# A change to a kernel

A Trainium2 kernel in raw Bass. Each change is traced through the code before it is run; then its result is given, and at the end why.

## The inputs

From the reference program:

~~~python
D_MODEL = 1024
BATCH = 1
SEQ = 256
DEPTH = 1
D_RNN = 1344
RNN_BLOCKS = 16
RNN_BLOCK_W = D_RNN // RNN_BLOCKS
RNN_CONV_W = 4
LRU_C = 8.0
N_HEADS = 16
N_KV = 4
HEAD_DIM = 64
GROUP = N_HEADS // N_KV
CMP_LEN = 32
CMP_STRIDE = 16
CMP_HIDDEN = 128
SEL_LEN = 64
N_SELECT = 16
WINDOW = 512
Q_BLOCK = 64
D_FF = 3 * D_MODEL
FFN_CONV_W = 3
EPS = 1e-6
NEG = -1e30
FORCE = 1e6
N_ATTN_HEADS = D_MODEL // (2 * HEAD_DIM)
N_GMLP_GROUPS = D_MODEL // (2 * HEAD_DIM)
ATTN_WIDTH = N_ATTN_HEADS * HEAD_DIM
GMLP_WIDTH = N_GMLP_GROUPS * HEAD_DIM
MIX_WIDTH = ATTN_WIDTH + GMLP_WIDTH
IN_PROJ_WIDTH = 3 * ATTN_WIDTH + 2 * GMLP_WIDTH
MOBA_BLOCK = 256
MOBA_TOPK = 3
Q_CHUNK = 128
GMLP_CHUNK = 128
ROPE_THETA = 10000.0
FFN_HIDDEN = -(-(8 * D_MODEL) // (3 * 256)) * 256
DEEPNORM_ALPHA = (2 * DEPTH) ** 0.25
DEEPNORM_BETA = (8 * DEPTH) ** -0.25
LN_EPS = 1e-5
RMS_EPS = 1e-6
NEG_INF = -1e30
_drawn_inputs = setup_inputs
def setup_inputs(seed=0):
    out = dict(first_inputs(seed))
    for name, value in second_inputs(seed + 1).items():
        if name != "x":
            out[name + "_2"] = value
    return out
def setup_inputs(seed=0):
    import zlib
    import numpy as np
    out = dict(_drawn_inputs(seed))
    spreads = {}
    factors = {'norm1_g': 5.643,
     'rg_b_a': 21.36,
     'rg_b_x': 8.0,
     'q_norm_g': 8.0,
     'k_cmp_norm_g': 127.148,
     'k_slc_norm_g': 8.0,
     'k_win_norm_g': 8.0,
     'cmp_pe_k': 8.0,
     'cmp_pe_v': 19.032,
     'norm2_g': 11.162,
     'ffn_conv_b': 10.908,
     'gmlp_ln_g_2': 200.0,
     'gmlp_ln_b_2': 200.0,
     'ln1_b_2': 2.772,
     'ln2_b_2': 2.9,
     'rnn_conv_b': 3.199,
     'attn_out_g_2': 64.0,
     'gmlp_out_g_2': 64.0,
     'b_spatial_2': 64.0}
    for name, (base, spread) in spreads.items():
        noise = np.random.default_rng([zlib.crc32(name.encode()), seed]).standard_normal(out[name].shape)
        drawn = base * np.exp(spread * noise) if base else spread * noise
        out[name] = jnp.asarray(drawn.astype(out[name].dtype))
    for name, factor in factors.items():
        out[name] = (out[name] * factor).astype(out[name].dtype)
    return out
~~~

## The kernel

This version passes the check below. Parts that the changes do not touch are left out, as marked.

~~~python
import numpy as np
import concourse.bass as bass
from concourse import mybir
from contextlib import ExitStack
F32 = mybir.dt.float32
F32R = mybir.dt.float32r
ACT = mybir.ActivationFunctionType
ALU = mybir.AluOpType
AX = mybir.AxisListType.X
P = 128
TOK = 256
NT = TOK // P
DM = 1024
KD = DM // P
# ... lines 15 to 17 left out
NA = 12
RB = D_RNN // 16
RG = 3
RG_TILES = (2, 3, 2, 2, 2)
RG_AT = tuple(sum(RG_TILES[:g]) for g in range(len(RG_TILES) + 1))
RG_OF = [(g, t) for g, n in enumerate(RG_TILES) for t in range(n)]
GATE_TILE = RG_AT[RG_TILES.index(3)] + 2
# ... lines 25 to 27 left out
HB = RB // 2
# ... lines 29 to 31 left out
NKV = 4
CMP_STRIDE = 16
NC = 15
CP = 16
# ... lines 36 to 39 left out
N_UP = 3 * DM // P
N_UP2 = 2816 // P
ALPHA = 2 ** 0.25
AW = 512
CHUNK = 2048
NRAW = 2
NSLOT = 3
# ... lines 47 to 50 left out
def rnn_rows(g):
    n = RG_TILES[g]
    first = RB * (RG_AT[g] + g)
# ... lines 54 to 94 left out
CHUNKS = chunk_list()
NCH = len(CHUNKS)
AT = {(kind, i): c for c, (kind, i, _, _) in enumerate(CHUNKS)}
OFFS = [sum(P * w for _, _, w, _ in CHUNKS[:c]) for c in range(NCH + 1)]
W0 = AT[("rnn", GATE_TILE)]
# ... lines 100 to 102 left out
SPLIT_NO = [sum(1 for x in CHUNKS[:c] if x[3]) for c in range(NCH)]
PLAIN = [c for c in range(NCH) if not CHUNKS[c][3]]
LOAD_ORDER = sorted(range(NCH), key=lambda c: c + (0 if CHUNKS[c][3] else 1.5))
def arrival_slots():
    last, uses, out = [None] * (NRAW + 3), [0] * (NRAW + 3), {}
    for c, (kind, i, _, is_split) in enumerate(CHUNKS):
        if not is_split:
            continue
        third = kind in ("wo", "up", "dn") or kind == "ro" and i >= 1 or kind == "in2" and i < 3
        slots = list(range(NRAW)) + [NRAW] * third + [NRAW + 1] * (kind in ("up2", "dn2"))
        slots += [NRAW + 2] * (kind == "kv")
        slot = min(slots, key=lambda n: -1 if last[n] is None else last[n])
        out[c] = (slot, last[slot], uses[slot])
        last[slot] = SPLIT_NO[c]
# ... lines 117 to 132 left out
    _n += _w
NCONST = _n
SPLIT_AHEAD = AT[("ri", 0)]
SIDE_FIRST = (AT[("q", 0)], AT[("q", 1)])
RG_LOG_A, RG_A, RG_SQUARES, RG_ROOTS, RG_INPUT, RG_SCAN = 0, 1, 2, 2, 3, 4
SUMS_FIRST = (("wo", 3), ("dn", N_UP // 2 - 1), ("in2", 9), ("wo2", 2))
# ... lines 139 to 145 stand in the diff
    g, n = divmod(u, 3)
    return g, int(n > 0), max(n - 1, 0)
def unit_at(w):
    return UNIT_WINDOWS.index(w) if w in UNIT_WINDOWS else None
def head_at(i):
    return 2 * (i % 2) + i // 2
def rg_group(w, step):
    if step >= 2 and W0 + w - step + 1 == AT["ri", 0]:
        return 0
    kind, g, _, _ = CHUNKS[max(0, W0 + w - step)]
# ... lines 156 to 158 left out
    for c, (kind, i, _, _) in enumerate(CHUNKS):
        if kind in kinds_by_reader:
# ... lines 161 to 169 left out
T0_NO = {}
for _c, (_kind, _i, _, _) in enumerate(CHUNKS):
    if (_kind in ("kv", "q", "wo", "in2") and _i % 2 or _kind == "wo2" and _i % 2 == 0
            or _kind == "dn" and _i == N_UP // 2 - 1 or _kind == "dn2" and _i == N_UP2 // 2 - 1):
        T0_NO[_c] = len(T0_NO)
# ... lines 175 to 180 left out
def two_block_program(nc, A_w, A_x, A_cols, A_consts, A_xt, A_g2, A_og, A_gln, A_ln1, A_ln2, A_ws, A_out):
    ctx = ExitStack()
    with ctx:
# ... lines 184 to 197 left out
        WH = put("WH", [P, NSLOT, CHUNK], F32R)
        WF = put("WF", [P, NSLOT, CHUNK], at=w_at)
        WL = put("WL", [P, NSLOT, CHUNK], F32R)
        a_at = top[0]
        AHL = put("AHL", [P, NA, 2, TOK], F32R)
        AH, AL = AHL[:, :, 0, :], AHL[:, :, 1, :]
# ... lines 204 to 212 left out
        def small(name, cols):
            off = st[0]
            st[0] += 4 * cols
            assert st[0] <= st_at + 2816
            return nc.alloc_sbuf_tensor_at(name, [P, cols], F32, offset=off, align_bytes=4)
# ... lines 218 to 249 left out
        ri2 = small("ri2", 16)
        ss1 = small("ss1", 4)
        ss1s = small("ss1s", 2)
        rs1 = small("rs1", 2)
        pmean = small("pmean", 16)
        zss = small("zss", 16)
# ... lines 256 to 262 stand in the diff
        ystd = small("ystd", 4)
        yeps = small("yeps", 1)
        junk = small("junk", 2)
        tmp = small("tmp", 69)
        XC = put("XC", [RP, 2, RG, TOK], at=pr)
        RGT = put("RGT", [RP, 2, RG, TOK], at=pr + 6144)
        TR = put("TR", [RP, RG, TOK], at=pr + 12288)
# ... lines 270 to 281 left out
        X0 = put("X0", [P, NT, DM], at=pr + 58368)
        XN = put("XN", [P, NT, DM], at=pr + 66560)
# ... lines 284 to 328 left out
        X3 = put("X3", [P, NT, DM], at=pr + 8192)
# ... lines 330 to 333 left out
        PS = ctx.enter_context(nc.psum_tensor("PS", [P, 8, 512], F32))
# ... lines 335 to 337 left out
        w_hi, w_lo, chunk_done, tile0_done, ri_part, y_gain, x_again, const_in = (sem(n) for n in (
            "w_hi", "w_lo", "chunk_done", "tile0_done", "ri_part", "y_gain", "x_again", "const_in"))
        fills_ready, rows_in, dg_ready, ws_in, out_done, act_own, dve_own = (sem(n) for n in (
            "fills_ready", "rows_in", "dg_ready", "ws_in", "out_done", "act_own", "dve_own"))
# ... lines 342 to 377 left out
        def wait_tile(eng, c, t):
            if t == 0:
                eng.wait_ge(tile0_done, T0_NO[c] + 1)
            else:
                eng.wait_ge(chunk_done, c + 1)
# ... lines 383 to 388 left out
        def wait_mb(eng, c, n=0):
# ... lines 390 to 392 left out
            else:
                eng.wait_ge(chunk_done, c + 1)
# ... lines 395 to 417 left out
        UP2_BANKS = (4, 6)
# ... lines 419 to 425 left out
        def _(eng):
            for c in LOAD_ORDER:
# ... lines 428 to 433 left out
                if CHUNKS[c][3]:
                    slot, before, _ = ARRIVAL[c]
                    if before is not None:
                        eng.wait_ge(w_lo, before + 1)
# ... lines 438 to 441 left out
                    if c == 0:
# ... lines 443 to 445 left out
                        rest = slice(KD + 4 * TOK, KD + KD * TOK)
                        eng.dma_start(XTG[:, rest], A_xt[:, rest]).then_inc(xt_in[2], 16)
# ... lines 448 to 452 left out
                else:
                    eng.wait_ge(chunk_done, c - NSLOT + 1)
                    eng.dma_start(plain(c), source).then_inc(plain_in[PLAIN.index(c) % 2], 16)
            pieces = ((0, 0, 512), (0, 512, DM), (1, 0, 512), (1, 512, 768), (1, 768, DM))
            for n, (t, lo, hi) in enumerate(pieces):
                eng.wait_ge(y_ln, 2 * NT + n + 1)
                eng.dma_start(A_out[t * P:(t + 1) * P, lo:hi], X3[:, t, lo:hi]).then_inc(out_done, 16)
            eng.wait_ge(out_done, 16 * len(pieces))
        @block.gpsimd
        def _(eng):
            own = [0]
            def link(ins):
                own[0] += 1
                ins.then_inc(pool_own, 1)
                eng.wait_ge(pool_own, own[0])
# ... lines 468 to 501 left out
            for t in range(NT):
                eng.wait_ge(rope_parts, t + 1)
                eng.tensor_tensor(RQK[:, 0, t, :], RT[:, t, 0, :], RT[:, t, 1, :], ALU.add).then_inc(roped, 1)
# ... lines 505 to 513 left out
        def _(eng):
            own = [0]
            def link(ins):
                own[0] += 1
                ins.then_inc(act_own, 1)
                eng.wait_ge(act_own, own[0])
            def split(c):
# ... lines 521 to 524 left out
                if c >= NSLOT:
                    eng.wait_ge(chunk_done, c - NSLOT + 1)
                eng.activation(WH[:, c % NSLOT, 0:CHUNKS[c][2]], raw(c), ACT.Copy).then_inc(w_hi, 1)
            def evict_hi(H, banks, done, hi, kps=range(4), first=0):
                for n, kp in enumerate(kps):
                    eng.wait_ge(done, first + n + 1)
# ... lines 531 to 547 left out
            def rg_first(G):
                eng.wait_ge(scan_ready, G + 1)
                eng.activation(AH[0:RP, RG_AT[G]:RG_AT[G + 1], :], XC[:, G % 2, 0:RG_TILES[G], :], ACT.Copy).then_inc(g_hi, 1)
# ... lines 551 to 561 left out
            def window(w):
                if w == 0:
# ... lines 564 to 570 left out
                    eng.activation(KSQ[0:NKV * CP, 0, 0:HD], PS[0:NKV * CP, 4, 0:HD], ACT.Square,
                                   accum_out=css[0:NKV * CP, :]).then_inc(kc_sq, 1)
# ... lines 573 to 633 left out
            def side(c):
# ... lines 635 to 651 left out
                if kind == "cmp":
                    eng.wait_ge(chunk_done, c + 1)
# ... lines 654 to 671 left out
                if kind == "w1":
                    if i == 0:
                        q_copy(0)
                    eng.wait_ge(chunk_done, c + 1)
# ... lines 676 to 712 left out
                if kind == "ro":
# ... lines 714 to 717 left out
                    if i in (0, 2):
                        part = slice(256 * i, 256 * i + 512)
                        eng.dma_start(X1[:, :, part], A_x.rearrange("(t p) d -> p t d", p=P)[:, :, part]).then_inc(x_again, 16)
# ... lines 721 to 726 left out
                if kind == "wo" and i % 2:
                    for t in range(NT):
                        n = i // 2
                        eng.wait_ge(x1_ready, NT * n + t + 1)
                        eng.activation(JK[:, 2 * n + t, :], X1[:, t, 512 * n:512 * n + 512], ACT.Square, scale=DM ** -0.5,
                                       accum_out=ss1[:, 2 * t + n:2 * t + n + 1]).then_inc(x1_sq, 1)
# ... lines 733 to 745 left out
                if kind == "dn" and i == N_UP // 2 - 1:
                    tile_hi(BH, XT_BANKS[3], xt3_done, xt3_hi, 0)
                    split(c + 2)
                    for a, b in ((LN1, A_ln1), (OGR, A_og), (GLN, A_gln)):
                        if a is LN1:
                            eng.wait_ge(chunk_done, c + 1)
# ... lines 752 to 827 left out
            def mr_squares(part):
                for t in range(NT):
                    eng.wait_ge(os_ready, NT * (1 - part) + t + 1)
                    eng.activation(ZQ[:, t, :], MR[:, t, AW * part:AW * part + AW], ACT.Square,
                                   accum_out=oss[:, 2 * part + t:2 * part + t + 1]).then_inc(os_ss, 1)
# ... lines 833 to 841 left out
            def norm_squares(n, t):
                j = NT * n + t
                eng.wait_ge(y_mean, j + 1)
                link(eng.activation(YJ[:, t, :], (X1 if n == 0 else X3)[:, t, :], ACT.Square, bias=ymean[:, j:j + 1],
                                    accum_out=yss[:, j:j + 1]))
# ... lines 847 to 851 left out
            def half_copy(c, n, bank):
                eng.wait_ge(chunk_done, c + 1)
# ... lines 854 to 868 left out
            def up_first(i):
                eng.wait_ge(up_prod, i + 1)
                if i >= NA:
                    eng.wait_ge(chunk_done, AT["dn", (i - NA) // 2] + 1)
                eng.activation(AH[:, i % NA, :], CG[:, i % 4, 0, :], ACT.Copy).then_inc(up_hi, 1)
# ... lines 874 to 878 left out
            def up2_first(i):
                eng.wait_ge(up_prod, N_UP + i + 1)
                if i >= NA:
                    eng.wait_ge(chunk_done, AT["dn2", (i - NA) // 2] + 1)
                eng.activation(AH[:, i % NA, :], SG[:, i % 4, :], ACT.Copy).then_inc(up_hi, 1)
            def gained_hi(k):
                eng.wait_ge(xt_in[min(k // 2, 2)], 16)
                eng.activation(CH[:, k, :], XT[:, k, :], ACT.Copy, scale=XTG[:, k:k + 1]).then_inc(xt_hi, 1)
            def first_high(k, arrived):
                eng.wait_ge(arrived, 16)
                part = slice(512 * (k % 4), 512 * (k % 4) + 512)
                eng.activation(WH[:, k // 4, part], raw(k // 4)[:, part], ACT.Copy)\
                   .then_inc(w_hi if k % 4 == 3 else w_part_hi, 1)
            def x_squares():
                for t in range(NT):
                    eng.wait_ge(x_in[t], 16)
                    eng.activation(XN[:, t, 0:512], X0[:, t, 0:512], ACT.Square, scale=DM ** -0.5,
                                   accum_out=ssx[:, 2 * t:2 * t + 1]).then_inc(x_sq, 1)
            head = KD + 2 * TOK
# ... lines 898 to 905 stand in the diff
            first_high(3, raw_in[ARRIVAL[0][0]])
            gained_hi(4)
            gained_hi(5)
            first_high(4, w1_in)
            first_high(5, w1_in)
            gained_hi(6)
            gained_hi(7)
            first_high(6, raw_in[ARRIVAL[1][0]])
            first_high(7, raw_in[ARRIVAL[1][0]])
            for c in range(NCH):
                if c == AT["cmp", 0]:
                    eng.wait_ge(const_in, 32)
                if rg_group(c - W0, RG_INPUT) == NG - 1:
# ... lines 919 to 921 left out
                if CHUNKS[c][:2] not in SUMS_FIRST and CHUNKS[c][0] != "ri" and c != W0 and c != UNIT_FIRST:
# ... lines 923 to 927 left out
                u = unit_at(c - W0)
                if u is not None:
# ... lines 930 to 936 left out
                if c >= W0:
                    window(c - W0)
# ... lines 939 to 941 left out
        def _(eng):
            own = [0]
            def link(ins):
                own[0] += 1
                ins.then_inc(dve_own, 1)
                eng.wait_ge(dve_own, own[0])
            def split(c):
# ... lines 949 to 952 left out
                eng.tensor_tensor(WL[:, c % NSLOT, 0:CHUNKS[c][2]], raw(c), f32(WH[:, c % NSLOT, 0:CHUNKS[c][2]]),
                                  ALU.subtract).then_inc(w_lo, 1)
            def evict_lo(H, L, banks, hi, lo, kps=range(4), first=0):
                for n, kp in enumerate(kps):
                    eng.wait_ge(hi, first + n + 1)
# ... lines 958 to 993 left out
            def rg_log_a(G):
# ... lines 995 to 998 left out
                eng.scalar_tensor_tensor(TR[:, 0:n, :], TR[:, 0:n, :], 1.0,
                                         c4[0:RP, RG_AT[G]:RG_AT[G + 1]].unsqueeze(2).broadcast_to([RP, n, TOK]),
                                         ALU.add, ALU.mult).then_inc(la_ready, 1)
# ... lines 1002 to 1017 left out
            def rg_second(G):
                eng.wait_ge(g_hi, G + 1)
                eng.tensor_tensor(AL[0:RP, RG_AT[G]:RG_AT[G + 1], :], XC[:, G % 2, 0:RG_TILES[G], :],
                                  f32(AH[0:RP, RG_AT[G]:RG_AT[G + 1], :]), ALU.subtract).then_inc(g_lo, 1)
# ... lines 1022 to 1035 left out
            def window(w):
# ... lines 1037 to 1049 left out
                if w == 3:
                    eng.wait_ge(gate_t_done, 1)
                    eng.tensor_scalar(gts[:, :].rearrange("p (t a n) -> p t a n", t=NT, a=2),
                                      PS[:, 4, TOK:2 * TOK - P].rearrange("p (t a n) -> p t a n", t=NT, a=2)[:, :, :, 0:GATE_COLS],
                                      0.5, 0.5, ALU.mult, ALU.add).then_inc(gate_ready, 1)
# ... lines 1055 to 1089 left out
            def decay_rates():
# ... lines 1091 to 1101 left out
                eng.scalar_tensor_tensor(q, p, -8.0, q, ALU.mult, ALU.add).then_inc(c4_ready, 1)
            def query_sums(n):
                for t in range(NT):
                    h = slice(NH * t + 8 * n, NH * t + 8 * n + 8)
                    eng.wait_ge(q_sq, NT * n + t + 1)
                    eng.tensor_reduce(qss[:, h], QSQ[:, t, :].rearrange("p (h d) -> p h d", h=8), AX, ALU.add).then_inc(q_ss, 1)
# ... lines 1108 to 1113 left out
            def input_normed():
                eng.wait_ge(chunk_done, AT["kv", 3] + 1)
# ... lines 1116 to 1120 left out
            def side(c):
# ... lines 1122 to 1133 left out
                if kind == "cmp" and i == 0:
# ... lines 1135 to 1138 left out
                    eng.tensor_tensor(JJ[:, :], ident[:, 0:64], ident[:, 64:P], ALU.add).then_inc(hk_zero, 1)
# ... lines 1140 to 1146 left out
                if kind == "q" and i >= 2:
# ... lines 1148 to 1151 left out
                    for half in range(2):
                        eng.tensor_tensor(XW[:, n, 8 * half:8 * half + 8, 0:NGC], tokens[:, :, half:half + NGC, 0],
                                          places[:, 8 * half:8 * half + 8].unsqueeze(2).broadcast_to([P, 8, NGC]),
                                          ALU.add).then_inc(xw_ready, 1)
# ... lines 1156 to 1171 left out
                if kind == "ao":
                    eng.wait_ge(chunk_done, c + 1)
# ... lines 1174 to 1181 left out
                if kind == "ro":
                    eng.wait_ge(chunk_done, c + 1)
# ... lines 1184 to 1190 left out
                    eng.tensor_tensor(t, t, RS2[:, 1, :], ALU.add).then_inc(m_ready, 1)
# ... lines 1192 to 1195 left out
                if kind == "wo" and i % 2:
# ... lines 1197 to 1204 left out
                    def x1_squares(t):
                        eng.wait_ge(x1_sq, 3 + t)
                        eng.scalar_tensor_tensor(ss1s[:, t:t + 1], ss1[:, 2 * t:2 * t + 1], EPS, ss1[:, 2 * t + 1:2 * t + 2],
                                                 ALU.add, ALU.add).then_inc(x1_ss, 1)
# ... lines 1209 to 1237 left out
                if kind == "in2":
                    if i in (1, 3):
                        b = i // 2
                        for t in range(NT):
# ... lines 1242 to 1256 left out
                            else:
                                link(ins)
                                eng.tensor_tensor(RQK[:, 1, t, :], RT[:, t, 0, :], RT[:, t, 1, :], ALU.add).then_inc(roped, 1)
# ... lines 1260 to 1279 left out
                    if i == 7:
# ... lines 1281 to 1284 left out
                        for t in range(NT):
# ... lines 1286 to 1288 left out
                            eng.tensor_tensor(ZT[:, t, :], ZT[:, t, :], GLN[:, 1, :], ALU.add).then_inc(zn_ready, 1)
# ... lines 1290 to 1330 left out
            def mr_scale(part):
                eng.wait_ge(rows_in, 48)
                for t in range(NT):
                    eng.wait_ge(os_rstd, NT * (1 - part) + t + 1)
                    m = MR[:, t, AW * part:AW * part + AW]
                    eng.scalar_tensor_tensor(m, m, ors[:, 2 * part + t:2 * part + t + 1],
                                             OGR[:, AW * part:AW * part + AW], ALU.mult, ALU.mult).then_inc(mr_ready, 1)
# ... lines 1338 to 1365 left out
            def up_second(i):
                eng.wait_ge(up_hi, i + 1)
                eng.tensor_tensor(AL[:, i % NA, :], CG[:, i % 4, 0, :], f32(AH[:, i % NA, :]), ALU.subtract)\
# ... lines 1369 to 1374 left out
            def up2_second(i):
                eng.wait_ge(up_hi, N_UP + i + 1)
                eng.tensor_tensor(AL[:, i % NA, :], SG[:, i % 4, :], f32(AH[:, i % NA, :]), ALU.subtract)\
# ... lines 1378 to 1384 left out
                eng.tensor_scalar(nb[:, 4 * (u % 2):4 * (u % 2) + 4], m, HD ** -0.5, None, ALU.mult)\
                   .then_inc(nb2_ready, 1)
            def unit2_pt(u):
                if u & 1:
                    eng.wait_ge(t2_done, u + 1)
                    eng.tensor_copy(pt2(u)[:, 1, :, :].rearrange("p h q -> p (h q)"), PS[:, 3, :])\
                       .then_inc(pt21_copied, 1)
# ... lines 1392 to 1405 stand in the diff
                def gain(t):
                    j = NT * n + t
                    eng.wait_ge(y_mean, j + 1)
                    eng.scalar_tensor_tensor(gained[:, t, :], y[:, t, :], ymean[:, j:j + 1], gains[:, 0, :],
                                             ALU.add, ALU.mult).then_inc(y_gain, 1)
                def root(t):
                    j = NT * n + t
                    eng.wait_ge(y_std, j + 1)
                    link(eng.reciprocal(yrs[:, j:j + 1], ystd[:, j:j + 1]))
                def finish(t, pieces=((0, 512), (512, DM))):
                    j = NT * n + t
                    eng.wait_ge(y_gain, j + 1)
                    for lo, hi in pieces:
                        half = slice(lo, hi)
                        eng.scalar_tensor_tensor(X3[:, t, half], gained[:, t, half], yrs[:, j:j + 1], gains[:, 1, half],
                                                 ALU.mult, ALU.add).then_inc(y_ln, 1)
# ... lines 1422 to 1428 stand in the diff
                    mean(0)
                    eng.wait_ge(gains_in, landed)
                    gain(0)
                    residual_sum(0, 1, 0)
                    root(0)
                    finish(0)
                    tile_lo(BH, BL, XT_BANKS[4], xt4_hi, xt4_lo, 0)
                    residual_sum(0, 1, 1)
# ... lines 1437 to 1439 left out
                    finish(1)
                    tile_lo(BH, BL, XT1_BANKS[4], xt4_hi, xt4_lo, 1)
                else:
                    residual_sum(1, 0, 0)
                    residual_sum(1, 0, 1)
                    mean(0)
                    eng.wait_ge(gains_in, landed)
                    gain(0)
# ... lines 1448 to 1457 stand in the diff
                if k:
                    eng.wait_ge(xt_hi, k)
                else:
                    eng.wait_ge(xt_ready, 1)
                eng.scalar_tensor_tensor(CL[:, k, :], XT[:, k, :], XTG[:, k:k + 1], f32(CH[:, k, :]), ALU.mult,
                                         ALU.subtract).then_inc(xt_lo, 1)
            def first_low(k):
                c, n = divmod(k, 4)
                eng.wait_ge(*high_of(k))
                part = slice(512 * n, 512 * n + 512)
                eng.tensor_tensor(WL[:, c, part], raw(c)[:, part], f32(WH[:, c, part]), ALU.subtract)\
                   .then_inc(w_lo if n == 3 else w_part_lo, 1)
            def x_squares():
                for t in range(NT):
                    eng.wait_ge(x_in[t], 16)
                    eng.scalar_tensor_tensor(XN[:, t, 512:DM], X0[:, t, 512:DM], 1.0 / DM, X0[:, t, 512:DM], ALU.mult, ALU.mult,
                                             accum_out=ssx[:, 2 * t + 1:2 * t + 2]).then_inc(x_sq2, 1)
# ... lines 1475 to 1479 left out
            def compressed_weights():
                eng.wait_ge(sc_exp, 1)
                eng.wait_ge(gate_ready, 1)
                link(eng.tensor_reduce(csm[:, :], SC[:, :, :, :].rearrange("p a h c -> p (a h) c"), AX, ALU.add))
# ... lines 1484 to 1579 left out
        def _(eng):
            def transposes(src, banks, ready, done, kps=range(4), first=0, halves=False):
                for t in range(NT):
                    if not halves:
                        eng.wait_ge(ready, first + t + 1)
# ... lines 1585 to 1593 left out
            def f_tile(out, c, col0, m, H, L, nk=KD, parts=P, first_use=False):
                s = c % NSLOT
                for k in range(nk):
                    wh = WH[0:parts, s, col0 + k * m:col0 + k * m + m]
# ... lines 1598 to 1601 left out
                eng.wait_ge(w_lo, SPLIT_NO[c] + 1)
                for k in range(nk):
                    wl = WL[0:parts, s, col0 + k * m:col0 + k * m + m]
                    last = eng.matmul(out, wl, H[0:parts, k, :], start=False, stop=(k == nk - 1))
                return last
            def hl_tile(bank, c, col0, HL):
                s = c % NSLOT
                for k in range(KD):
                    wh = WH[:, s, col0 + P * k:col0 + P * k + P]
                    eng.matmul(PS[:, bank, :], wh, HL[:, k, :, :].rearrange("p a t -> p (a t)"), start=(k == 0), stop=False)
                eng.wait_ge(w_lo, SPLIT_NO[c] + 1)
                for k in range(KD):
                    wl = WL[:, s, col0 + P * k:col0 + P * k + P]
                    last = eng.matmul(PS[:, bank, 0:TOK], wl, HL[:, k, 0, :], start=False, stop=(k == KD - 1))
                return last
            def hl_high(bank, c, col0, HL, t, ks, lo_ready):
# ... lines 1618 to 1620 left out
                for k in ks:
                    if k % 2 == 0:
                        eng.wait_ge(lo_ready, 4 * t + k // 2 + 1)
                    wh = WH[:, s, col0 + P * k:col0 + P * k + P]
                    eng.matmul(both, wh, HL[:, k, :, tile], start=(t == 0 and k == 0),
                               stop=False, skip_group_check=True)
            def hl_low(bank, c, col0, HL):
                s = c % NSLOT
                for k in range(KD):
                    wl = WL[:, s, col0 + P * k:col0 + P * k + P]
                    last = eng.matmul(PS[:, bank, 0:TOK], wl, HL[:, k, 0, :], start=False, stop=(k == KD - 1),
                                      skip_group_check=True)
                return last
            def tile0_under_norm(banks, c, HL, lo_ready):
                eng.wait_ge(w_hi, SPLIT_NO[c] + 1)
# ... lines 1636 to 1638 left out
                eng.wait_ge(w_hi, SPLIT_NO[c + 1] + 1)
                for v in range(2):
                    hl_high(banks[1] + v, c + 1, 1024 * v, HL, 0, range(KD), lo_ready)
            def tile1_pass(bank, c, HL, lo_ready):
                for v in range(2):
                    hl_high(bank + v, c, 1024 * v, HL, 1, range(KD), lo_ready)
                eng.wait_ge(w_lo, SPLIT_NO[c] + 1)
# ... lines 1646 to 1648 left out
            def t_part(out, c, cols, ks, H, L, t, start, stop):
                s = c % NSLOT
                tile = slice(P * t, P * t + P)
                for n, (k, lo_) in enumerate(ks):
                    wh = WH[:, s, lo_:lo_ + cols]
                    eng.matmul(out, H[:, k, tile], wh, start=(start and n == 0), stop=False)
                    eng.matmul(out, L[:, k, tile], wh, start=False, stop=False)
                eng.wait_ge(w_lo, SPLIT_NO[c] + 1)
                for n, (k, lo_) in enumerate(ks):
                    last = eng.matmul(out, H[:, k, tile], WL[:, s, lo_:lo_ + cols], start=False, stop=(stop and n == len(ks) - 1))
                return last
            def t_half(c, banks, i, H, L, first_half=0):
                for t in range(NT):
                    last = t_part(PS[:, banks[t], :], c, 512, [(4 * (i % 2) + k, 512 * k) for k in range(4)], H, L, t,
                                  i % 2 == first_half, i % 2 != first_half)
                    if i % 2 != first_half and t == 0:
                        last.then_inc(tile0_done, 1)
                return last
            def tile_transposes(src, banks, ready, first, per_tile, done, t):
                for kp in range(4):
                    if per_tile == 1 and kp == 0 or per_tile == 2 and kp % 2 == 0:
                        eng.wait_ge(ready, first + per_tile * t + kp // 2 * (per_tile - 1) + 1)
# ... lines 1671 to 1682 left out
            def scores(bank, qt, head_pair):
                nk = P * (qt + 1)
                for r in range(4):
                    q, k = head_pair(r, nk)
                    last = eng.matmul(PS[:, bank + r % 2, nk * (r // 2):nk * (r // 2) + nk], q, k, start=(r < 2), stop=(r >= 2),
                                      skip_group_check=True)
                return last
            def unit_qk(u):
                g, qt, br = unit_of(u)
                if u == 0:
                    eng.wait_ge(hk_ready, 1)
                    eng.wait_ge(hvx_ready, 1)
                else:
                    eng.wait_ge(exp_done, u)
                for r in range(4):
                    h = 4 * g + r
                    rows = slice(64 * (h % 2), 64 * (h % 2) + 64)
                    keys = KT[rows, br, g, :] if qt else KT[rows, :, g, 0:P]
                    out = PS[:, 2 + r % 2, TOK * (r // 2):TOK * (r // 2) + TOK]
                    last = eng.matmul(out if qt else out.rearrange("p (e k) -> p e k", e=2), QT[rows, h // 2, P * qt:P * qt + P], keys,
                                      start=(r < 2), stop=(r >= 2), skip_group_check=True)
                last.then_inc(qk_done, 1)
# ... lines 1705 to 1834 left out
            def main(c):
                kind, i, _, is_split = CHUNKS[c]
                if is_split and c >= 2:
                    eng.wait_ge(w_hi, SPLIT_NO[c] + 1)
# ... lines 1839 to 1841 left out
                if kind == "kv":
                    b = 4 + 2 * (i // 2)
                    if i < 2:
                        for k in range(4 * i, 4 * i + 4):
# ... lines 1846 to 1854 left out
                            for t in range(NT):
                                eng.matmul(PS[:, b + t, :], CH[:, k, P * t:P * t + P], WL[:, c, cols], start=False, stop=False)
                            eng.wait_ge(xt_lo, k + 1)
                            for t in range(NT):
                                last = eng.matmul(PS[:, b + t, :], CL[:, k, P * t:P * t + P], WH[:, c, cols], start=False,
                                                  stop=(k == KD - 1))
                                if k == KD - 1 and t == 0:
                                    last.then_inc(tile0_done, 1)
# ... lines 1863 to 1877 left out
                if kind == "w1":
                    w = plain(c).rearrange("p (l n) -> p l n", l=16)
                    eng.wait_ge(xw_ready, 2 * i + 2)
                    eng.wait_ge(hk_zero, 5)
                    for l in range(16):
                        b = l % 2
                        last = eng.matmul(PS[64 * b:64 * b + 64, 2 + i, 0:P], XW[:, i, l, :], w[:, l, :], start=(l < 2),
                                          stop=(l >= 14), skip_group_check=True)
                if kind == "rnn":
                    if c == W0 + 2:
# ... lines 1888 to 1898 stand in the diff
                    eng.wait_ge(mb_dve, RNN_THROUGH[i])
                    w = plain(c).rearrange("p (a n) -> p a n", a=2)
                    banks = {}
                    for m, t in enumerate(gate_order(i)):
                        banks[t] = mb_bank(MB_NO[c] + m)
                        for which in range(2):
                            last = eng.matmul(PS[0:RP, banks[t], 256 * which:256 * which + 256],
                                              w[0:RP, which, RP * t:RP * t + RP], XC[:, i % 2, t, :], start=(which == 0),
                                              stop=(t == 2), skip_group_check=True)
                        if t == 2:
                            last.then_inc(ri_part, 1)
                    for which in range(2):
                        cols = slice(256 * which, 256 * which + 256)
                        other = w[:, which, RP * RG_TILES[i]:gate_cols(i)]
                        ins = eng.matmul(PS[64:64 + HB, banks[0], cols], other[0:HB], XC[0:HB, i % 2, 1, :],
                                         start=False, stop=(which == 1), skip_group_check=True)
                        last = eng.matmul(PS[0:HB, banks[1], cols], other[64:64 + HB], XC[64:64 + HB, i % 2, 0, :],
                                          start=False, stop=(which == 1), skip_group_check=True)
                    ins.then_inc(ri_part, 1)
                if kind == "ao":
# ... lines 1919 to 1921 left out
                    elif i == 1:
# ... lines 1923 to 1925 left out
                    s = c % NSLOT
                    out = PS[:, ao_banks(i), :]
                    parts = (range(6), range(6, KD)) if i == 0 else (range(KD),)
                    for ks in parts:
                        if ks[0] == 6:
                            eng.wait_ge(o_lo, 8)
                        for j in range(2):
                            for k in ks:
                                eng.matmul(out[:, j, :], WH[:, s, 1024 * j + P * k:1024 * j + P * k + P],
                                           CHL[:, k, :, :].rearrange("p a t -> p (a t)"), start=(k == 0), stop=False,
                                           skip_group_check=True)
                        eng.wait_ge(w_lo, SPLIT_NO[c] + 1)
# ... lines 1938 to 1941 left out
                if kind == "ro":
# ... lines 1943 to 1956 left out
                    eng.wait_ge(w_lo, SPLIT_NO[c] + 1)
# ... lines 1958 to 1960 left out
                if kind == "wo":
# ... lines 1962 to 1971 left out
                    elif i == 2:
                        wo_part(c, 0, 0)
                        eng.wait_ge(w_hi, SPLIT_NO[c + 1] + 1)
                        eng.wait_ge(m_lo, 8)
                        wo_part(c + 1, 1, 0).then_inc(tile0_done, 1)
# ... lines 1977 to 1989 left out
                if kind in ("dn", "dn2"):
                    first_bank, before, n_all = (2, 0, N_UP // 2) if kind == "dn" else (0, N_UP, N_UP2 // 2)
                    def down_half(cc, j, t, n):
                        return t_part(PS[:, first_bank + 2 * t + n, :], cc, 512,
                                      [((2 * j + k) % NA, 1024 * k + 512 * n) for k in range(2)], AH, AL, t,
                                      j == 0, j == n_all - 1)
                    eng.wait_ge(up_lo, before + 2 * i + 2)
                    if i < n_all - 2:
                        for t in range(NT):
                            for n in range(2):
                                last = down_half(c, i, t, n)
                    elif i == n_all - 2:
                        for n in range(2):
                            down_half(c, i, 0, n)
                        if kind == "dn":
                            down_half(c, i, 1, 0)
                        eng.wait_ge(w_hi, SPLIT_NO[c + 1] + 1)
                        eng.wait_ge(up_lo, before + 2 * i + 3)
                        eng.wait_ge(up_hi, before + 2 * i + 4)
                        s = (c + 1) % NSLOT
                        outs = [PS[:, first_bank + n, :] for n in range(2)]
                        units = [(2 * i + 2 + k) % NA for k in range(2)]
                        def weights(W, k, n):
                            return W[:, s, 1024 * k + 512 * n:1024 * k + 512 * n + 512]
                        for n in range(2):
                            eng.matmul(outs[n], AH[:, units[0], 0:P], weights(WH, 0, n), start=False, stop=False)
                            eng.matmul(outs[n], AL[:, units[0], 0:P], weights(WH, 0, n), start=False, stop=False)
                            eng.matmul(outs[n], AH[:, units[1], 0:P], weights(WH, 1, n), start=False, stop=False)
                        eng.wait_ge(w_lo, SPLIT_NO[c + 1] + 1)
                        for n in range(2):
                            eng.matmul(outs[n], AH[:, units[0], 0:P], weights(WL, 0, n), start=False, stop=False)
                            eng.matmul(outs[n], AH[:, units[1], 0:P], weights(WL, 1, n), start=False, stop=False)
                        eng.wait_ge(up_lo, before + 2 * i + 4)
                        for n in range(2):
                            last = eng.matmul(outs[n], AL[:, units[1], 0:P], weights(WH, 1, n), start=False, stop=True)
                        last.then_inc(tile0_done, 1)
                        for n in range(kind == "dn", 2):
                            last = down_half(c, i, 1, n)
                    else:
                        ins = down_half(c, i, 1, 0)
                        if kind == "dn":
# ... lines 2031 to 2037 stand in the diff
                        eng.wait_ge(roped, 4)
                    if i == 8:
                        eng.wait_ge(z_ready, NT)
                    if i < 2:
                        for t, j in (((0, 0), (0, 1), (1, 0)), ((1, 1),))[i]:
                            eng.wait_ge(w_hi, SPLIT_NO[c - i + j] + 1)
                            eng.wait_ge(xt3_lo, 4 * t + 2 * j + 2)
                            last = t_part(PS[:, IN2_BANKS[0] + t, :], c - i + j, 512, [(4 * j + kk, 512 * kk) for kk in range(4)],
# ... lines 2046 to 2048 left out
                            elif t == 0:
                                last.then_inc(tile0_done, 1)
                    else:
                        last = t_half(c, (IN2_BANKS[b], IN2_BANKS[b] + 1), i, BH, BL)
                if kind == "wo2":
# ... lines 2054 to 2058 left out
                    if i == 3:
                        for t in range(NT):
                            last = t_part(PS[:, 2 * t + 1, :], c, 512, [(4 + kk, 512 * kk) for kk in range(4)], CH, CL, t,
                                          True, False)
                            if t == 0:
                                transposes(MR, XT_BANKS["m"], mr_ready, mrt_done, kps=(0, 1), first=NT)
                    elif i == 1:
                        last = t_half(c, (0, 2), i, CH, CL, first_half=1)
                    else:
                        def wo2_part(cc, n, t, ks=range(4)):
                            return t_part(PS[:, 2 * t + n, :], cc, 512, [(kk, 512 * kk) for kk in ks], CH, CL, t, False, 3 in ks)
                        if i == 0:
                            wo2_part(c, 0, 0).then_inc(tile0_done, 1)
                            eng.wait_ge(w_hi, SPLIT_NO[c + 1] + 1)
                            wo2_part(c + 1, 1, 0).then_inc(tile0_done, 1)
# ... lines 2074 to 2086 left out
                last.then_inc(chunk_done, 1)
# ... lines 2088 to 2095 left out
            def after(c):
# ... lines 2097 to 2145 left out
                        transposes(MR, XT_BANKS["m"], mr_ready, mrt_done, kps=(2, 3))
                        unit2_pv(3)
                if kind == "wo2" and i == 2:
                    tile0_under_norm(UP2_BANKS, c + 1, BHL, xt4_lo)
                    tile_transposes(X3, XT1_BANKS[4], y_ln, 0, 2, xt4_done, 1)
            eng.wait_ge(fills_ready, 1)
            for _ in range(11):
# ... lines 2153 to 2159 stand in the diff
                if c >= W0:
                    window(c - W0)
def _f(w):
    return w.reshape(-1, P, w.shape[1]).transpose(1, 0, 2)
def kernel(**inputs):
    import numpy as np
    import concourse.bacc as bacc
# ... lines 2167 to 2170 left out
    sizes = [D_RNN, D_RNN, DM] + [kvw] * 6 + [3 * NH, DM, DM]
# ... lines 2172 to 2197 left out
    def gates_blocks(g):
# ... lines 2199 to 2201 left out
        for which, w in enumerate((a["rg_w_a"], a["rg_w_x"])):
# ... lines 2203 to 2209 left out
            first, second = rows_of[0, 64:64 + HB], rows_of[1, 0:HB]
# ... lines 2211 to 2213 left out
    for kind, i, width, _ in CHUNKS:
# ... lines 2215 to 2307 left out
~~~

## The check

Each version is built for the chip and then run in the instruction-level simulator with its race detector on. The run must end, and the outputs must be finite and agree with the reference within bounds. A version can fail by a data race, a semaphore race, a deadlock, NaN or inf, wrong values, a read of memory that it has not written, or a refusal by the build. The simulator fills memory that was never written with NaN and refuses most reads of bytes that still belong to an earlier tile.

## Change 1, to the kernel above

~~~diff
--- before.py
+++ after.py
@@ -139,7 +139,7 @@
 NU = 12
 UNIT_WINDOWS = (5, 7, 9, 10, 11, 12, 14, 15, 16, 17, 19, 20)
 UNIT_FIRST = W0 + UNIT_WINDOWS[3]
-QK_INSIDE = W0 + UNIT_WINDOWS[5]
+QK_INSIDE = tuple(W0 + UNIT_WINDOWS[u] for u in (5, 7, 8, 9))
 PT_FIRST = W0 + UNIT_WINDOWS[3] + 2
 NU2 = 4
 def unit_of(u):
@@ -256,7 +256,7 @@
         zrs = small("zrs", 16)
         oss = small("oss", 4)
         ors = small("ors", 4)
-        ysum = small("ysum", 8)
+        ysum = small("ysum", 9)
         ymean = small("ymean", 4)
         yss = small("yss", 4)
         yrs = small("yrs", 4)
@@ -898,8 +898,8 @@
             eng.dma_start(XTG[:, 0:head], A_xt[:, 0:head]).then_inc(xt_in[0], 16)
             eng.dma_start(XTG[:, head:KD + 4 * TOK], A_xt[:, head:KD + 4 * TOK]).then_inc(xt_in[1], 16)
             first_high(0, w0_in[0])
+            gained_hi(1)
             first_high(1, w0_in[1])
-            gained_hi(1)
             gained_hi(2)
             gained_hi(3)
             first_high(2, raw_in[ARRIVAL[0][0]])
@@ -1392,14 +1392,23 @@
             def residual_sum(n, t, h):
                 if n == 0:
                     wait_tile(eng, AT["wo2", 2 * h], t)
-                elif t and h:
-                    eng.wait_ge(chunk_done, NCH)
                 else:
                     eng.wait_ge(tile0_done, T0_NO[NCH - 1] + 1 + t)
                 o = (X1, X3)[n][:, t, 512 * h:512 * h + 512]
                 k = 4 * n + 2 * t + h
                 link(eng.scalar_tensor_tensor(o, o, ALPHA, PS[:, 2 * t + h, :], ALU.mult, ALU.add,
                                               accum_out=ysum[:, k:k + 1]))
+            def last_quarter(quarter):
+                if quarter:
+                    eng.wait_ge(chunk_done, NCH)
+                else:
+                    eng.wait_ge(tile0_done, T0_NO[NCH - 1] + 3)
+                part = slice(256 * quarter, 256 * quarter + 256)
+                o = X3[:, 1, 512:DM][:, part]
+                link(eng.scalar_tensor_tensor(o, o, ALPHA, PS[:, 3, part], ALU.mult, ALU.add,
+                                              accum_out=ysum[:, 7 + quarter:8 + quarter]))
+                if quarter == 0:
+                    link(eng.tensor_scalar(ysum[:, 6:7], ysum[:, 6:7], ysum[:, 7:8], None, ALU.add))
             def layer_norm(n):
                 y, gained = (X1, X3) if n == 0 else (X3, X1)
                 gains, gains_in, landed = ((LN1, rows_in, 48), (LN2, rows_in, 64))[n]
@@ -1422,7 +1431,8 @@
                 def mean(t):
                     j = NT * n + t
                     k = 4 * n + 2 * t
-                    eng.tensor_scalar(ymean[:, j:j + 1], ysum[:, k:k + 1], ysum[:, k + 1:k + 2], -1.0 / DM, ALU.add, ALU.mult)\
+                    rest = 8 if j == 3 else k + 1
+                    eng.tensor_scalar(ymean[:, j:j + 1], ysum[:, k:k + 1], ysum[:, rest:rest + 1], -1.0 / DM, ALU.add, ALU.mult)\
                        .then_inc(y_mean, 1)
                 if n == 0:
                     residual_sum(0, 0, 1)
@@ -1448,10 +1458,11 @@
                     root(0)
                     finish(0, ((0, 512),))
                     residual_sum(1, 1, 0)
-                    residual_sum(1, 1, 1)
+                    finish(0, ((512, DM),))
+                    last_quarter(0)
+                    last_quarter(1)
                     mean(1)
                     gain(1)
-                    finish(0, ((512, DM),))
                     root(1)
                     finish(1, ((0, 512), (512, 768), (768, DM)))
             def gained_lo(k):
@@ -1888,11 +1899,13 @@
                         eng.wait_ge(gate_tanh, 2)
                     bank = mb_bank(MB_NO[c])
                     for j in range(2):
+                        if j and c in QK_INSIDE:
+                            unit_qk(unit_at(c - W0))
                         last = f_tile(PS[0:RP, bank, 256 * j:256 * j + 256], c, KD * RP * j, RP, BH, BL)
                 if kind == "mg":
                     bank = mb_bank(MB_NO[c])
                     for j in range(2):
-                        if j and c == QK_INSIDE:
+                        if j and c in QK_INSIDE:
                             unit_qk(unit_at(c - W0))
                         last = f_tile(PS[:, bank, 256 * j:256 * j + 256], c, 1024 * j, P, BH, BL)
                 if kind == "ri":
@@ -2031,7 +2044,24 @@
                             tile_transposes(X1, XT_BANKS[3], x2_ready, 0, 1, xt3_done, 0)
                         if kind == "dn2":
                             ins.then_inc(tile0_done, 1)
-                        last = down_half(c, i, 1, 1)
+                        if kind == "dn":
+                            last = down_half(c, i, 1, 1)
+                        else:
+                            units = [(2 * i + k) % NA for k in range(2)]
+                            for quarter in range(2):
+                                first = 512 + 256 * quarter
+                                out = PS[:, first_bank + 3, 256 * quarter:256 * quarter + 256]
+                                for k in range(2):
+                                    wh = WH[:, c % NSLOT, 1024 * k + first:1024 * k + first + 256]
+                                    eng.matmul(out, AH[:, units[k], P:TOK], wh, start=False, stop=False, skip_group_check=True)
+                                    eng.matmul(out, AL[:, units[k], P:TOK], wh, start=False, stop=False, skip_group_check=True)
+                                eng.wait_ge(w_lo, SPLIT_NO[c] + 1)
+                                for k in range(2):
+                                    wl = WL[:, c % NSLOT, 1024 * k + first:1024 * k + first + 256]
+                                    last = eng.matmul(out, AH[:, units[k], P:TOK], wl, start=False, stop=(quarter == 1 and k == 1),
+                                                      skip_group_check=True)
+                                if quarter == 0:
+                                    last.then_inc(tile0_done, 1)
                 if kind == "in2":
                     b = i // 2
                     if i == 6:
@@ -2153,7 +2183,7 @@
                 eng.matmul(PS[:, 4, 0:P], WARM[:, :], WARM[:, :], start=True, stop=True)
             for c in range(NCH):
                 u = unit_at(c - W0)
-                if u is not None and c != QK_INSIDE:
+                if u is not None and c not in QK_INSIDE:
                     unit_qk(u)
                 main(c)
                 after(c)
~~~

### Trace

1. Inventory.
- `QK_INSIDE` becomes a tuple for units 5, 7, 8, 9 and is used in `rnn`, `mg` and the outer loop (banks 2, 3; `exp_done`, `qk_done`).
- `ysum` goes from 8 to 9 columns.
- ACT swaps `gained_hi(1)` and `first_high(1, ...)`.
- `residual_sum(1,1,1)` gives way to `last_quarter(0)` and `last_quarter(1)` (bank 3, `tile0_done`, `chunk_done`, `ysum` 6, 7, 8).
- `mean` picks column 8 for j == 3.
- `finish(0, ((512, DM),))` moves earlier.
- PE's final `dn2` half in bank 3 is split in two column parts, with one extra `tile0_done`.

2. Units. `UNIT_WINDOWS[5,7,8,9]` = 12, 15, 16, 17, so four chunks skip the outer `unit_qk(u)`. Could one be neither `rnn` nor `mg`, so that its unit is never issued? `chunk_list` is left out, so the kinds cannot be printed for those windows. In a matching chunk the call comes once, at j == 1, and the outer loop skips it by `c not in QK_INSIDE`; the count on `qk_done` stays one per unit and in order. It writes banks 2 and 3, while `f_tile` holds `mb_bank(...)`. Unit 5 already runs this way inside a chunk. A later `exp_done` wait can stall only if ACT needs this chunk's end before the previous unit's exp; those ACT lines are left out, and nothing printed shows a cycle.

3. Space. `small` asserts `st[0] <= st_at + 2816`; one column adds 4 bytes. Several `small` calls are left out, so the total cannot be formed. Alignment is 4, so a ninth column moves later names without splitting an element.

4. ACT swap. `gained_hi(1)` waits `xt_in[min(0,2)]` = `xt_in[0]` at 16. That DMA brings columns 0 to KD+2*TOK, which is gains plus k = 0 and 1. Could the swap change a counter another engine reads? `first_high` 0, 1, 2, 3 still occur in that order, and `gained_hi` 1, 2, 3 likewise; `w_part_hi` and `xt_hi` are different semaphores. Both waits are on DMAs whose issue does not depend on ACT's next step. Closed.

5. `tile0_done` for the last chunk. Let T = `T0_NO[NCH-1]`. At `i == n_all - 2` PE posts T+1 when tile 0 is complete. In the last chunk `ins = down_half(c, i, 1, 0)` posts T+2 (bank 2), and quarter 0 posts T+3. `residual_sum(1,0,*)` waits T+1, `residual_sum(1,1,0)` waits T+2, `last_quarter(0)` waits T+3, and `last_quarter(1)` waits `chunk_done` at NCH. No later chunk uses `tile0_done`, so the extra count disturbs nobody.

6. Arithmetic of the split. i = 10, units (20 % 12, 21 % 12) = (8, 9). Old `down_half(c, 10, 1, 1)` read weights at 1024*k + 512, width 512. New `first` is 512 then 768, width 256, giving the same columns. H*WH, L*WH and H*WL are all present for each k. The output is `PS[:, 3, 0:256]`, then `PS[:, 3, 256:512]`, all `start=False` onto sums from i = 0 to 9, so the written bits survive. Quarter 0 never has `stop=True`; the Trainium skill's PSUM page says that hardware allows a synchronised read mid-group, and that `last_mm` has no observable effect on hardware.

7. Sums on DVE. `residual_sum(1,1,0)`: k = 6, writes `ysum[6]`. `last_quarter(0)` writes `ysum[7]`, then the linked `tensor_scalar` makes `ysum[6] += ysum[7]`. `last_quarter(1)` writes `ysum[8]`. `mean(1)`: j = 3, `rest` = 8, so it adds columns 6 and 8. All are ordered by `link`. For j = 0, 1, 2 `rest` = k+1. Column 8 is written before it is read. Operands are legal: one PSUM tensor input, one SBUF tensor, and pointer scalars.

8. Moved `finish`. It waits `y_gain` ≥ 3, met by `gain(0)` (j = 2). `root(0)` is linked and comes after `y_std`, itself after ACT's squares of `X3[:, 0]`. Its write is to tile 0, whereas `last_quarter` touches `X3[:, 1]`. The output DMA takes pieces in the order (0,low), (0,high), (1,...), which the five `y_ln` increments still follow. No stale read results.

9. Bank 3 in time. Can DVE read the bank while PE writes it? PE, after quarter 0's `last.then_inc(tile0_done, 1)`, goes straight on to quarter 1: `eng.matmul(out, AH..., wh, ...)` into `PS[:, 3, 256:512]`, with only a `w_lo` wait that has already been met. That is four plus two matmuls of 256 columns, and none waits for DVE. DVE, released at T+3, runs `scalar_tensor_tensor(o, o, ALPHA, PS[:, 3, 0:256], ...)` over all 128 partitions.
The bytes are disjoint (0 to 1023 against 1024 to 2047), but both lie in one 2 KiB bank and in the same four quadrants. The Trainium skill's PSUM page says a TensorE write and a VectorE read of one bank and quadrant raise `PSUM_COLLISION`, disjoint columns included, and that guarding has to be by bank.

10. Is there an indirect order? DVE reaches `last_quarter(0)` after `residual_sum(1,1,0)` and a half of `finish(0)`. These may delay it past quarter 1 in time, but neither waits for quarter 1; the only wait that covers quarter 1 is `chunk_done` at NCH, and it sits in `last_quarter(1)`, after the read. The old code had that wait before any read of bank 3, and `residual_sum(1,1,0)` read bank 2, which was already finished. So the pair is left unordered on every schedule.

11. Weighing. Counters, sums, weight slices and output order hold. The unseen window kinds and small-column total remain open, without a printed fault. The bank 3 overlap is new, and its only closing wait is missing before the first read. It does not change bytes, so wrong values are not the first expectation; an ordering check that works by bank should report it. Forecast: a race between the DVE read of bank 3's first half and PE's matmuls into its second half.

Verdict before the run: it fails with a data race (chance of passing: 20 in 100).

### Result

The version failed with a data race.

~~~text
PsumBankConflict: PSUM bank conflict (core 0): DVE READ(PS) and the earlier PE WRITE(PS) both use PSUM bank 3, partitions 0-31, and nothing orders them: the earlier instruction is PE instruction #4533 and engine DVE is only synchronized with PE instructions through #4527.
Prior Instruction I-8949 :  PE Matmult out=[dt.float32@PS_set+1792:[[4096, 128], [1, 256]]] in=[dt.float32r@WL_52_set+5888:[[6144, 128], [1, 256]], dt.float32r@AHL_53_set+4736:[[6144, 128], [1, 128]]] start_tensor_calc=False stop_tensor_calc=True tile_size=(128, 128) tile_position=(0, 0)  update:S[chunk_done]++1
Current Instruction I-3546 : DVE TensorScalarPtr wait:S[tile0_done]>=17 out=[dt.float32@X3_161_set+1536:[[2048, 128], [1, 256]], dt.float32@ysum_93_set+7:[[9, 128], [1, 1]]] in=[dt.float32@X3_161_set+1536:[[2048, 128], [1, 256]], 1.189207115002721, dt.float32@PS_set+1536:[[4096, 128], [1, 256]]] op0=AluOpType.mult reverse0=False op1=AluOpType.add reverse1=False apply_transpose=False is_tensor_scalar_addr=False is_scalar_tensor_tensor=True is_tensor_tensor_scan=False negate_second_output=False  update:S[dve_own]++1
~~~

## Trying a fix

Step 9 found this. PE #4533 is quarter 1's last matmul: `PS+1792` is bank 3, column 256. The DVE read at `PS+1536` has `tile0_done>=17`, T+3, covering PE only through #4527, six matmuls earlier. Quarter 1 needs another bank to keep the overlap.

~~~diff
--- before.py
+++ after.py
@@ -1406,8 +1406,10 @@
                 part = slice(256 * quarter, 256 * quarter + 256)
                 o = X3[:, 1, 512:DM][:, part]
-                link(eng.scalar_tensor_tensor(o, o, ALPHA, PS[:, 3, part], ALU.mult, ALU.add,
+                link(eng.scalar_tensor_tensor(o, o, 1.0 if quarter else ALPHA, PS[:, 3 + quarter, 0:256], ALU.mult, ALU.add,
                                               accum_out=ysum[:, 7 + quarter:8 + quarter]))
                 if quarter == 0:
                     link(eng.tensor_scalar(ysum[:, 6:7], ysum[:, 6:7], ysum[:, 7:8], None, ALU.add))
+                    o = X3[:, 1, 768:DM]
+                    link(eng.scalar_tensor_tensor(o, o, ALPHA, PS[:, 3, 256:512], ALU.mult, ALU.add))
             def layer_norm(n):
                 y, gained = (X1, X3) if n == 0 else (X3, X1)
@@ -2051,15 +2053,17 @@
                             for quarter in range(2):
                                 first = 512 + 256 * quarter
-                                out = PS[:, first_bank + 3, 256 * quarter:256 * quarter + 256]
+                                out = PS[:, first_bank + 3 + quarter, 0:256]
                                 for k in range(2):
                                     wh = WH[:, c % NSLOT, 1024 * k + first:1024 * k + first + 256]
-                                    eng.matmul(out, AH[:, units[k], P:TOK], wh, start=False, stop=False, skip_group_check=True)
+                                    eng.matmul(out, AH[:, units[k], P:TOK], wh, start=(quarter == 1 and k == 0), stop=False,
+                                               skip_group_check=True)
                                     eng.matmul(out, AL[:, units[k], P:TOK], wh, start=False, stop=False, skip_group_check=True)
                                 eng.wait_ge(w_lo, SPLIT_NO[c] + 1)
-                                for k in range(2):
-                                    wl = WL[:, c % NSLOT, 1024 * k + first:1024 * k + first + 256]
-                                    last = eng.matmul(out, AH[:, units[k], P:TOK], wl, start=False, stop=(quarter == 1 and k == 1),
-                                                      skip_group_check=True)
+                                wl = WL[:, c % NSLOT, first:first + 256]
+                                last = eng.matmul(out, AH[:, units[0], P:TOK], wl, start=False, stop=(quarter == 1),
+                                                  skip_group_check=True)
                                 if quarter == 0:
+                                    last = eng.matmul(PS[:, first_bank + 3, :], AH[:, units[1], P:TOK],
+                                                      WL[:, c % NSLOT, 1536:2048], start=False, stop=True)
                                     last.then_inc(tile0_done, 1)
                 if kind == "in2":
~~~

Bank 3 gets its last write before T+3, through a full-width closing product. Quarter 1's other five products go to bank 4, read only after `chunk_done`; DVE adds bank 3's older sum first. Every product still occurs once, and no `tile0_done` count or `ysum` column is added. Bank 4 is likely free, since PE waited for the last `up_lo`. The left-out eviction lines, the kinds of the four windows and the space total remain risks. Chance of passing: 82 in 100.

The patched version passed the check.

The pass confirms that the bank 3 reads are ordered, and the patch cures the fault; it was not run on a chip. Five of quarter 1's six products still run beside `last_quarter(0)`. The sixth now comes before `tile0_done`, and DVE gains one linked operation. That bank 4 is free was a guess at left-out eviction lines; the check reported no conflict there. No other printed place needs mending.

## Why change 1 failed

The rule is in the message (bank and partitions) and in the Trainium skill's PSUM page: guard by bank × quadrant, not by address. Before the change, `wait_ge(chunk_done, NCH)` inside `residual_sum(1, 1, 1)`, ahead of its read, protected bank 3.

A chip would be harmed where the two accesses overlap in time: the PSUM page reports a collision error and wrong read data for a TensorE write against a VectorE read, disjoint columns included. That overlap was not run on a chip.

The trace in hindsight. The forecast was right, and by the right cause. Steps 9 and 10 decided it. Step 11 is false for a chip in "It does not change bytes": the PSUM page says colliding readers mostly get wrong data. Step 2 rested on left-out window kinds and step 3 on an unformed space total. The patched version keeps the `QK_INSIDE` tuple, the nine `ysum` columns, the ACT swap and the moved `finish`, so the check accepts them together.

To carry over. When one output bank is split by columns so that a reader may start early, check that the writer's later matmuls go to another bank, or that a wait orders them against the read, whichever side comes first; disjoint columns of one bank and quadrant do not separate TensorE from VectorE.
